# A change to a kernel

A Trainium2 kernel in raw Bass for eight cores. Each change is traced through the code before it is run; then its result is given, and at the end why.

## The inputs

From the reference program:

~~~python
D_MODEL = 1024
BATCH = 32
SEQ = 2048
DEPTH = 1
N_META = 16
D_CONV = D_MODEL
CONV_WIDTH = 3
GLA_HEADS = 4
DK = D_MODEL // 2
DV = D_MODEL
HEAD_K = DK // GLA_HEADS
HEAD_V = DV // GLA_HEADS
GATE_RANK = 16
GATE_NORMALIZER = 16.0
CHUNK = 64
EPS = 1e-6
IN_SPLITS = (D_CONV, D_CONV, D_CONV, D_CONV, DK, DK, DV, DV, GATE_RANK, GATE_RANK, D_MODEL, D_MODEL)
N_IN = sum(IN_SPLITS)
kernel_name = "hybrid_gated_shortconv_bigla_block"
def setup_inputs(seed: int = 0) -> dict:
    key = jax.random.key(seed)
    ks = jax.random.split(key, 16)
    nrm = lambda k, shape, scale: jax.random.normal(k, shape, jnp.float32) * scale
    return {
        "x": nrm(ks[0], (BATCH, SEQ, D_MODEL), 1.0),
        "meta_tokens": nrm(ks[1], (N_META, D_MODEL), 1.0),
        "norm_pre": 1.0 + nrm(ks[2], (DEPTH, D_MODEL), 0.05),
        "w_in": nrm(ks[3], (DEPTH, D_MODEL, N_IN), D_MODEL ** -0.5),
        "conv_w": nrm(ks[4], (DEPTH, CONV_WIDTH, D_CONV), CONV_WIDTH ** -0.5),
        "w_gate_fwd": nrm(ks[5], (DEPTH, GATE_RANK, DK), GATE_RANK ** -0.5),
        "b_gate_fwd": nrm(ks[6], (DEPTH, DK), 0.1),
        "w_gate_bwd": nrm(ks[7], (DEPTH, GATE_RANK, DK), GATE_RANK ** -0.5),
        "b_gate_bwd": nrm(ks[8], (DEPTH, DK), 0.1),
        "gla_norm": 1.0 + nrm(ks[9], (DEPTH, HEAD_V), 0.05),
        "w_out_conv": nrm(ks[10], (DEPTH, D_CONV, D_MODEL), D_CONV ** -0.5),
        "w_out_gla": nrm(ks[11], (DEPTH, DV, D_MODEL), DV ** -0.5),
        "w_merge_out": nrm(ks[12], (DEPTH, D_MODEL, D_MODEL), D_MODEL ** -0.5),
        "norm_post": 1.0 + nrm(ks[13], (DEPTH, D_MODEL), 0.05),
    }
~~~

## The kernel

This version passes the check below. Parts that the changes do not touch are left out, as marked.

~~~python
import numpy as np
import ml_dtypes
from contextlib import ExitStack
import concourse.bass as bass
import concourse.mybir as mybir
from concourse.bass_utils import run_bass_kernel_spmd
F32 = mybir.dt.float32
BF16 = mybir.dt.bfloat16
U16 = mybir.dt.uint16
AF = mybir.ActivationFunctionType
ALU = mybir.AluOpType
N_CORES = 8
# ... lines 13 to 15 left out
KB = 1024
# ... lines 17 to 49 left out
class Gauge:
    def __init__(self, name):
        self.name, self.waits, self.us, self.nbytes, self.func = name, [], 0.0, 0, None
    def wait_ge(self, unit, value):
        self.waits.append(unit)
    def follows(self, *unit):
        self.waits.append(unit)
    def then_inc(self, sem, n):
        return self
# ... lines 59 to 64 left out
    def transpose(self, out, in_, identity):
        return self.spend(0.056)
# ... lines 67 to 69 left out
        elif func in (AF.Silu, AF.Tanh):
# ... lines 71 to 102 left out
        self.engine, self.place, self.bank, self.before = {}, {}, {}, {}
    def add(self, unit, engines, rank):
        self.units.append((unit, engines, rank))
    def make(self, gauge_of):
        end, due, cands = {}, {}, {e: [] for e in self.order}
        after, missing, users = {}, {}, {}
# ... lines 109 to 140 left out
        for u, engines, _ in self.units:
# ... lines 142 to 222 left out
class Waiter:
    def __init__(self, e):
        self.e, self.seen = e, {}
    def wait_ge(self, sem, value):
        if self.seen.get(sem.name, 0) < value:
            self.e.wait_ge(sem, value)
            self.seen[sem.name] = value
    def follows(self, *unit):
        pass
def build_program(NB):
    nc = bass.Bass("TRN2", target_bir_lowering=False, dynamic_dma_scratch_size=2048)
    def din(name, shape, dt=F32):
        return nc.dram_tensor(name, list(shape), dt, kind="ExternalInput").ap()
# ... lines 236 to 255 left out
    REG = {}
# ... lines 257 to 260 left out
        REG[name] = sb(name, [128, size // 2], BF16)
    def at(region, off, n, dt=BF16, p=(0, 128)):
        size = 4 if dt == F32 else 2
        ap = REG[region][p[0]:p[1], off // 2:(off + n * size) // 2]
        return ap if dt == BF16 else ap.bitcast(dt)
# ... lines 266 to 268 left out
    ident = sb("ident", [128, 128], BF16)
# ... lines 270 to 283 left out
    CONST = {"gbias": (gbias[:], gbias_d), "gpre": (gpre[:], gpre_d), "ident": (ident[:], ident_d),
# ... lines 285 to 288 left out
    def onT(j, t, n):
# ... lines 290 to 316 left out
    def kin(s, h, d, a=0, n=1024):
        return at("GR", slot(s, h) + d * 2048 + a * 2, n)
# ... lines 319 to 332 left out
    def ktf(t, a, n):
        return at("KT" if t == 0 else "MT", a * 2, n)
    def ktb(t, a, n):
        return at("KT", KB + t * 512 + a * 2, n)
# ... lines 337 to 362 left out
    def sum_buf(b, hh, what, n, c, m=512):
        if what == "u" and not (b and hh):
            return at("GR", 32 * KB + "T1 T2 T3 T4".split().index(n) * 4096 + c * 1024, m)
# ... lines 366 to 368 left out
        if what == "o":
            return at("GR", off + (32 * KB if hh else 0), m) if b or not hh else at("OS", off, m)
        return at("OS" if what == "u" else "AT", off, m)
    def view(hh, what, c, s):
        if what == "u":
            return strips("uT", 2048, c, hh * 1024 + s * 512)
        if what == "o":
            return strips("onT", 2048, c, hh * 1024 + s * 512)
# ... lines 377 to 387 left out
    def part_buf(i, s):
        return at("ON" if i else "KT" if s else "TF", 0, 512, F32)
# ... lines 390 to 408 left out
    def mT(d, a, n):
        return at("GR", 16 * KB + d * 2048 + a * 2, n)
# ... lines 411 to 413 left out
    def xres(hh, il):
        i = il % NXR[hh]
        return at("ycT", i * 4096, 1024, F32) if hh else at("GR", 32 * KB + i * 4096, 1024, F32)
    def yout(hh, il):
        i = il % NY[hh]
        return at("OS", i * 4096, 1024, F32) if hh else at("GR", 40 * KB + i * 4096, 1024, F32)
# ... lines 420 to 434 left out
    LOADS = {"W1": [], "W2": [], "KT": []}
# ... lines 436 to 440 left out
        before = []
# ... lines 442 to 464 left out
    def reserve_groups(b, hh):
        for p in range(4):
            for g in range(4):
                x = group_no(g, p)
                reserve("W2", ("a", b, hh, g, p), (g, p), "a", 10 * KB if x % 2 else 0, 4096, ("s6", b, hh, g, p, "m6"), False)
                reserve("W2", ("b", b, hh, g, p), (g, p), "b", 7168 if x % 2 else 4096, 3072, ("s6", b, hh, g, p, "m3"), False)
    for b in range(NB):
# ... lines 472 to 486 left out
        for s in range(4):
            reserve("W2", ("v", b, s), ("v", s), "v", 10 * KB, 4096, ("v", b, s, 1, 3), b == 0)
# ... lines 489 to 515 left out
        return "wl", pool, LOADED[key]
    def w_whole(pool, n):
        blk, kind, off, size, _, _ = LOADS[pool][n]
        return at(pool, off, size // 2 if kind in "ab" else BLK_OFF[blk][1])
# ... lines 520 to 525 stand in the diff
        return "s6", b, hh, 2, 3, "m3"
    def y_last(b, hh):
        return "s6", b, hh, 1, 3, "m3"
    def o_last(b, hh):
        return "s6", b, hh, 3, 3, "m3"
    def half_before(b, s, h):
        return (b, s, 0) if h else (b, s - 1, 1) if s else (b - 1, 3, 1)
    def slot_free(b, s, h):
# ... lines 534 to 537 left out
        if not b:
            return [("sc", 0, 15)] if h or s else []
# ... lines 540 to 547 left out
    def banks_of(u):
        if u[0] in ("s6", "pg"):
            return 1 if u[-1] in ("m1", "m2", "m5") else 0
        return {"t7": 2, "g": 2, "mst": 1}.get(u[0], 1)
    def freed_by(u):
        k = u[0]
        if k == "s6":
            b, hh, g, p, m = u[1:]
            return {"m1": fin(b, hh, g, p, 1, 0), "m2": ("fo", b, hh, g, p, 0, 0), "m5": ("fo", b, hh, g, p, 0, 1)}[m]
# ... lines 557 to 564 stand in the diff
            return "bs", u[1], u[2], u[3], 0 if u[3] == 7 else 1
        return ({"mtr": "mev", "mlr": "mle", "mg": "mgx", "mk": "mke", "mktr": "mkt", "mv": "mve", "mst": "mse",
                 "lr": "lre", "g": "gx", "k": "ke", "q": "qe", "v": "ve", "S": "cpp", "O": "nm", "r": "rsl",
                 "cc": "cca", "cx": "cxm", "z": "zs", "cb": "cbm", "t7": "sc7"}[k],) + u[1:]
    plan = Plan(banks_of, freed_by)
    book = {"sems": None}
    def signal(u):
# ... lines 572 to 574 left out
        if k == "st" and plan.engine.get(u) == "sp":
            return "st", "d", u[2] % 4
        if k in ("ft",):
            return "ft", u[4] if u[1] else 0
        if k == "bt":
            return "bt", u[3] % 2
        if k == "ox":
            return "ox", u[3] % 2, u[4]
        if k == "wl":
            _, kind, off, _, first, _ = LOADS[u[1]][u[2]]
            return "wl", u[1], kind, off, "cast" if first else "dma"
        if k == "wb":
            _, kind, off, _, _, _ = LOADS[u[1]][u[2]]
# ... lines 588 to 595 left out
            return ("const", "tables") if u[1] in TABLES else u
        if k in ("sms", "xm"):
            return k, "sp"
# ... lines 599 to 605 stand in the diff
    NX = 18
    NTR = 16
    TABLES = ("smask", "convw", "maskb", "glag")
    DMAS = ("x", "ft", "bt", "ox", "wl", "wb", "pl", "ps", "ldx", "yst", "const", "woc", "wo", "tfi", "sms", "xm", "cwg")
    def done(*u):
        if book["sems"] is None:
            return u, 0
        return book["sems"][signal(u)], book["value"][u]
    def sig(*u):
        if book["sems"] is None:
            return None, 0
        return book["sems"][signal(u)], 16 if u[0] in DMAS or signal(u)[:2] == ("st", "d") else 1
    def halfway(engine):
        return (None, 0) if book["sems"] is None else (book["sems"]["halfway", engine], 1)
    def bank(*u):
        return bank_ap(plan.bank[u][0] if u in plan.bank else 0)
    def pair(*u):
        return psp[plan.bank[u][0] // 2 if u in plan.bank else 0]
    def bank_free(q, *u):
        for o in plan.before.get(u, ()):
            q.wait_ge(*done(*freed_by(o)))
    def tensor_program(e, q, order):
        def tokens(b, t, n):
            for i in range(t // 128, (t + n - 1) // 128 + 1):
                q.wait_ge(*done("st", b, i))
# ... lines 631 to 634 left out
        for u in order:
            kind, a = u[0], u[1:]
            bank_free(q, *u)
            if u in CHAIN:
                q.follows(*CHAIN[u])
            if kind == "stp":
                q.wait_ge(*done("sc", 0, a[0]))
                q.wait_ge(*done("const", "ident"))
                out = bank(*u).bitcast(BF16)
# ... lines 644 to 649 stand in the diff
                q.wait_ge(*done("const", "ident"))
                out = bank(*u).bitcast(BF16)
                for k in range(8):
                    last = e.transpose(out[:, k * 16:(k + 1) * 16], metau[:, k * 128:(k + 1) * 128], ident[0:16, 0:16])
# ... lines 654 to 672 left out
            elif kind == "mktr":
                q.wait_ge(*done("mkin", a[0]))
                e.transpose(bank(*u).bitcast(BF16)[0:16, 0:128], kinm, ident[:]).then_inc(*sig(*u))
# ... lines 676 to 686 left out
            elif kind == "lr":
# ... lines 688 to 690 left out
                if b:
                    q.follows("s6", b - 1, 1, 3, 3, "m7")
# ... lines 693 to 699 left out
            elif kind == "g":
# ... lines 701 to 703 left out
                if s or h:
                    q.follows("eq", *half_before(b, s, h), d)
# ... lines 706 to 710 left out
            elif kind in ("k", "q"):
# ... lines 712 to 714 left out
                if s or h:
                    q.follows(kind + "m", *half_before(b, s, h), 1)
                elif b:
                    q.follows(*((("s6", b - 1, 1, 3, 3, "m4"), o_last(b - 1, 1)) if kind == "k" else
                                (("t7", b - 1, 1, 0), ("t7", b - 1, 1, 1)))[blk])
                project(bank(*u), (kind, b, s), h * 1024 + blk * 512, 512).then_inc(*sig(*u))
            elif kind == "v":
                b, s, h, pr = a
                q.wait_ge(*done(*w_load(("v", b, s))))
                tokens(b, h * 1024 + pr * 256, 256)
                for f in slot_free(b, s, h):
                    q.follows(*f)
                if b and not s and not h:
                    q.follows("t7", b - 1, 1, 4 + pr)
                for z in range(2):
                    t = h * 1024 + (pr * 2 + z) * 128
                    for k in range(8):
                        last = e.matmul(bank(*u)[:, z * 256:(z + 1) * 256], lhsT=uT(k, t, 128), rhs=w_ap(("v", b, s), k * 256, 256),
                                        start=k == 0, stop=k == 7)
# ... lines 734 to 740 stand in the diff
                for z in range(1 if (h, pr) == (1, 3) else 2):
                    i = pr * 2 + z
                    last = e.matmul(bank(*u)[:, z * 256:(z + 1) * 256], lhsT=ktf(pr // 2 if b else 0, i % 4 * 128, 128),
                                    rhs=vbuf(s, h, i), start=True, stop=True)
                last.then_inc(*sig(*u))
            elif kind == "S":
                b, s, n = a
                h, n1 = int(n < 4), 7 - 2 * (n % 4)
                q.follows("P", b, s, 1, 3)
                if n >= 2:
                    q.follows("O", b, s, n - 2)
                for d in range(2):
                    q.wait_ge(*done("km", b, s, h, d))
                    q.wait_ge(*done("qm", b, s, h, d))
                for d in range(2):
                    for z in range(2):
                        c = (n1 - z) * 128
                        last = e.matmul(bank(*u)[:, d * 256 + z * 128:d * 256 + z * 128 + 128], lhsT=kin(s, h, d, c, 128),
                                        rhs=qin(s, h, d, c, 128), start=True, stop=True)
                last.then_inc(*sig(*u))
# ... lines 761 to 767 stand in the diff
                for z in range(1 if n == 7 else 2):
                    q.wait_ge(*done("ve", b, s, h, (n1 - z) // 2))
                    last = e.matmul(bank(*u)[:, z * 256:(z + 1) * 256], lhsT=ktb(n % 2, (1 - z) * 128, 128), rhs=vbuf(s, h, n1 - z),
                                    start=True, stop=True)
                last.then_inc(*sig(*u))
            elif kind == "O":
# ... lines 774 to 776 left out
                q.follows("Pb", b, s, n)
# ... lines 778 to 786 left out
                        q.wait_ge(*done("be", b, s, (n * 2 + z - 1) // 2, (z + 1) % 2))
                        last = e.matmul(out, lhsT=qin(s, h, 1, i * 128, 128), rhs=at("SB", (n * 2 + z) % 5 * 512, 256),
                                        start=False, stop=True)
                last.then_inc(*sig(*u))
# ... lines 791 to 797 stand in the diff
                b, hh, j, p = a
                c, n = CUTS[hh][p]
                q.wait_ge(*done(*w_load((kind, b, hh, j))))
# ... lines 801 to 808 left out
            elif kind in ("z", "cb"):
# ... lines 810 to 812 left out
                if kind == "cb":
                    q.follows("zm", b, hh, j, n)
                project(bank(*u), (kind, b, hh, j), hh * 1024 + n * 512, 512).then_inc(*sig(*u))
            elif kind == "s6":
                b, hh, g, p, m = a
                me = (b, hh, g, p)
                q.follows("P", b, 3, 1, 3)
# ... lines 820 to 830 left out
                src = "uyuo"[g]
                if what[0] == "T":
                    for c in (0, 1):
                        q.wait_ge(*done("t" + src, b, hh, c, "T1 T3 T2 T4".split().index(what)))
                elif src == "u":
                    tokens(b, hh * 1024, 1024)
                else:
                    for j in range(0, 4) if what[1] == "1" else range(4, 8):
                        n = int(what[2] == "2")
                        q.wait_ge(*(done(*conv_out(b, hh, j, n)) if src == "y" else done("rm", b, j, hh * 2 + n)))
                out = bank("s6", *me, "m2" if m == "m2" else "m5" if m in ("m5", "m3") else "m1")
                for c in range(4):
                    if what[0] == "B":
                        rhs = view(hh, src, 4 * (what[1] == "2") + c // 2 * 2, what[2] == "2")[:, c % 2, :]
                    elif what == "T3" and src != "u":
                        rhs = view(hh, src, c // 2 * 2, 1)[:, c % 2, :]
                    else:
                        rhs = sum_buf(b, hh, src, what, c)
# ... lines 849 to 892 left out
    def copy_to(e, out, in_, scale=None):
        if e is nc.scalar or e.__class__ is Gauge and e.name == "act":
            return e.activation(out=out, in_=in_, func=AF.Copy, scale=scale) if scale is not None else e.activation(out=out, in_=in_, func=AF.Copy)
        if scale is None:
            return e.tensor_copy(out=out, in_=in_)
        on_pool = e is nc.gpsimd or e.__class__ is Gauge and e.name == "pool"
        return e.tensor_scalar(out=out, in0=in_, scalar1=scale, scalar2=1.0 if on_pool else None, op0=ALU.mult,
                               op1=ALU.mult if on_pool else ALU.bypass)
    def evacuate(e, q, u):
        kind, a = u[0], u[1:]
        if kind == "st":
            _, i = a
# ... lines 905 to 910 stand in the diff
            if b:
                q.wait_ge(*done(*fin(b - 1, 1, 2, 3, 0, 1)))
            for g in range(4):
                last = copy_to(e, lr_rows(g, h), bank("lr", b, h)[32 * g:32 * g + 16, 0:512])
            last.then_inc(*sig(*u))
        elif kind in ("ke", "qe"):
# ... lines 917 to 919 left out
            if s or h:
                for d in range(2):
                    q.wait_ge(*done(me + "m", *half_before(b, s, h), d))
            elif b:
                q.wait_ge(*done(*y_last(b - 1, 1)))
                for i in (6, 7):
                    q.wait_ge(*done("st", b, i))
            out = kraw(blk * 512, 512) if me == "k" else qraw(blk * 512, 512)
            copy_to(e, out, bank(me, b, s, h, blk)[:, 0:512], None if me == "k" else 128.0 ** -0.5).then_inc(*sig(*u))
        elif kind == "ve":
            b, s, h, pr = a
            q.wait_ge(*done("v", b, s, h, pr))
            for f in slot_free(b, s, h):
                q.wait_ge(*done(*f))
            copy_to(e, vbuf(s, h, pr * 2, 512), bank("v", b, s, h, pr)[:, 0:512]).then_inc(*sig(*u))
        elif kind == "fe":
# ... lines 936 to 939 left out
            if t == 0:
                q.wait_ge(*done(*(("tfi", b, s) if b else ("mse", s))))
                copy_to(e, sf(s, h, i), tf(1)).then_inc(*sig(*u))
            else:
                q.wait_ge(*done("fs", b, s, (t - 1) // 8, (t - 1) % 8))
                q.wait_ge(*done("ek", b, s, (t - 1) // 8, 0))
                copy_to(e, sf(s, h, i), tf((t + 1) % 2), dc(s, (t - 1) // 8, 0, (t - 1) % 8)).then_inc(*sig(*u))
        elif kind == "be":
# ... lines 948 to 955 left out
            copy_to(e, at("SB", (t + 1) % 5 * 512, 256), tb((t + 1) % 2), dc(s, h, 1, n1 - z)).then_inc(*sig(*u))
        elif kind in ("tu", "ty", "to"):
            b, hh, c, n = a
            what, c2 = kind[1], 2 * c
            if n == 0 and kind == "tu":
                tokens = range(hh * 8, hh * 8 + 8)
                for i in tokens:
                    q.wait_ge(*done("st", b, i))
# ... lines 964 to 974 left out
            elif n == 0 and kind == "ty":
# ... lines 976 to 978 left out
                if hh:
                    q.wait_ge(*done(*y_last(b, 0)))
                    if b + 1 < NB:
                        for i in (6, 7):
                            q.wait_ge(*done("st", b + 1, i))
                else:
                    for d in range(2):
                        q.wait_ge(*done("qm", b, 3, 1, d))
                        q.wait_ge(*done("km", b, 3, 1, d))
            elif n == 0:
# ... lines 989 to 997 left out
                else:
                    q.wait_ge(*done("O", b, 3, 7))
                    if not b:
                        q.wait_ge(*done("sc", 0, 15))
# ... lines 1002 to 1019 left out
        elif kind == "zp":
# ... lines 1021 to 1023 left out
            q.wait_ge(*done("t2", *a))
# ... lines 1025 to 1045 left out
        elif kind in ("pc0", "pc5"):
            n, = a
            if kind == "pc0":
# ... lines 1049 to 1051 left out
                if n < 2:
                    q.wait_ge(*done("st", 0, 15))
                    q.wait_ge(*done("st", 0, 14))
                    q.wait_ge(*done("st", 0, 13))
                    q.wait_ge(*done("st", 0, 12))
                copy_to(e, prep_out(n, 2, 3), prep_raw(n, 0, 3)).then_inc(*sig(*u))
            else:
                q.wait_ge(*done("pc0", n))
                q.wait_ge(*done("pc3", n))
                copy_to(e, prep_out(n, 0, 2), prep_raw(n, 2, 2)).then_inc(*sig(*u))
# ... lines 1062 to 1068 left out
    def scalar_program(e, q, order):
        halves = []
        for u in order:
            kind, a = u[0], u[1:]
            if kind in ("sa", "msq"):
                if kind == "sa":
                    b, i = a
                    _, src, two = x_buf(b, i)
                    q.wait_ge(*done("x", b, i))
                    if b == 0:
                        q.follows("mtab")
                        if i >= 4:
                            q.wait_ge(*done("st", 0, i - 4))
                    elif i % 8 >= 2:
                        q.wait_ge(*done("st", b, i - 2))
# ... lines 1084 to 1086 left out
                else:
                    q.wait_ge(*done("xm"))
                    src, out, acc_ = metax, metau, stat_of("m", 0)[0:16, 0:1]
                e.activation(out=out, in_=src, func=AF.Square, scale=1.0 / 32.0, accum_out=acc_).then_inc(*sig(*u))
# ... lines 1091 to 1121 left out
            elif kind == "gx":
# ... lines 1123 to 1125 left out
                if s or h:
                    q.wait_ge(*done("ek", *half_before(b, s, h), d))
                    q.wait_ge(*done("eq", *half_before(b, s, h), d))
                elif b:
                    for i in (4, 5):
                        q.wait_ge(*done("sc", b, i))
# ... lines 1132 to 1137 left out
            elif kind == "ek":
# ... lines 1139 to 1146 left out
                e.activation(out=kin(s, h, d), in_=e1(d), func=AF.Exp, scale=1.0 / 16.0)
# ... lines 1148 to 1155 left out
            elif kind == "sm":
                b, s, n = a
                q.wait_ge(*done("S", b, s, n))
                pb, ps_, pn = (b, s, n - 2) if n >= 2 else (b, s - 1, n + 6) if s else (b - 1, 3, n + 6)
                if pb >= 0:
                    q.wait_ge(*done("sq", pb, ps_, pn))
# ... lines 1162 to 1174 left out
            elif kind == "rsl":
# ... lines 1176 to 1182 left out
                src = part_source(q, b, "r", j, n) if b and n >= 2 else bank("r", b, j, n)[:, 0:512]
                if not (b and n >= 2):
                    q.wait_ge(*done("r", b, j, n))
                e.activation(out=rs_buf(n % 2), in_=src, func=AF.Silu).then_inc(*sig(*u))
            elif kind == "gs":
                b, x, i, s = a
                q.wait_ge(*done("pg", b, x, {(0, 0): "m1", (0, 1): "m6", (1, 1): "m7"}[(i, s)]))
                if x:
# ... lines 1191 to 1198 stand in the diff
                    q.wait_ge(*done(*fin(b, 0, 3, 3, 0, 0)))
                e.activation(out=part_buf(i, s), in_=bank("pg", b, x, "m1"), func=AF.Copy).then_inc(*sig(*u))
            elif kind == "cca":
# ... lines 1202 to 1222 left out
            elif kind == "zs":
# ... lines 1224 to 1228 left out
                src = part_source(q, b, "z", j, n) if paired(b, hh, j) else bank("z", *a)[:, 0:512]
                if not paired(b, hh, j):
                    q.wait_ge(*done("z", *a))
                e.activation(out=szb(n), in_=src, func=AF.Silu).then_inc(*sig(*u))
# ... lines 1233 to 1238 left out
            elif kind == "th":
                b, hh, g, p, i, s = a
                me = (b, hh, g, p)
                if (i, s) == (1, 0):
                    q.wait_ge(*done("s6", *me, "m4"))
                    src = bank("s6", *me, "m1")
                else:
                    q.wait_ge(*done("fo", *a))
                    src = quarter(hh, g, i, s)
                if (i, s) in ((1, 0), (0, 1)):
                    merge_free(q, b, hh, g, p, i, s)
                e.activation(out=acc(g, i, s), in_=src, func=AF.Tanh, scale=0.5).then_inc(*sig(*u))
# ... lines 1251 to 1279 left out
    def merge_free(q, b, hh, g, p, i, s):
# ... lines 1281 to 1288 left out
        for n in range(2):
            if g < 2 and s == 0:
                q.wait_ge(*done(*conv_out(*conv_before(b, 8 + c[2], 1), n)))
            elif g < 2:
                q.wait_ge(*done("t2", *c, n))
# ... lines 1294 to 1298 left out
    def quarter_free(q, b, hh, g, p, i, s):
# ... lines 1300 to 1307 left out
        elif g in GATE:
# ... lines 1309 to 1322 left out
        elif hh:
            if s == 1 and i == 0:
                q.wait_ge(*done("P", b, 3, 1, 3))
# ... lines 1326 to 1333 stand in the diff
                if not b:
                    q.wait_ge(*done("wb", "W1", LOADED[key]))
    def vector_program(e, q, order):
        def scaled(out, in0, scalar, in1, op0, op1):
            return e.scalar_tensor_tensor(out=out, in0=in0, scalar=scalar, in1=in1, op0=op0, op1=op1)
        for u in order:
# ... lines 1340 to 1343 left out
            elif kind == "sc":
                b, i = a
                _, src, two = x_buf(b, i)
                q.wait_ge(*done("sb", b, i))
                q.wait_ge(*done("const", "gpre"))
                if b or i:
                    q.follows("sc", b if i else b - 1, i - 1 if i else 15)
                scaled(split(us_buf(b, i), two), src, stat_of("x", i)[:, 2:3], split(gpre[:], two), ALU.mult, ALU.mult).then_inc(*sig(*u))
# ... lines 1352 to 1394 left out
            elif kind in ("km", "qm"):
                b, s, h, d = a
                k = kind == "km"
# ... lines 1398 to 1400 left out
                out = (kin if k else qin)(s, h, d)
                e.tensor_tensor(out=out, in0=out, in1=kraw() if k else qraw(), op=ALU.mult).then_inc(*sig(*u))
            elif kind == "fs":
                b, s, h, i = a
                t = h * 8 + i
                add = bank("P", b, s, h, i // 2)[:, i % 2 * 256:i % 2 * 256 + 256]
                q.wait_ge(*done("P", b, s, h, i // 2))
# ... lines 1408 to 1419 left out
            elif kind == "bs":
# ... lines 1421 to 1423 left out
                add = bank("Pb", b, s, n)[:, z * 256:(z + 1) * 256]
                q.wait_ge(*done("Pb", b, s, n))
# ... lines 1426 to 1451 left out
            elif kind == "nm":
                b, s, n = a
                q.wait_ge(*done("rs", b, s, n))
# ... lines 1455 to 1462 stand in the diff
                    last = scaled(at("ON", n % 2 * KB + (1 - z) * 512, 256), bank("O", b, s, n)[:, z * 256:(z + 1) * 256],
                                  stat_of("o", n)[:, 2 + z:3 + z], glag[:], ALU.mult, ALU.mult)
                last.then_inc(*sig(*u))
            elif kind == "rm":
# ... lines 1467 to 1474 stand in the diff
                c, n = CUTS[hh][p]
                q.wait_ge(*done("cx", *a))
                q.wait_ge(*done("cca", *a))
# ... lines 1478 to 1481 left out
                if old:
                    q.wait_ge(*done("ed", *old))
                    for m in range(2):
                        q.wait_ge(*done("t2", *old, m))
# ... lines 1486 to 1489 left out
            elif kind in ("t0", "t2"):
# ... lines 1491 to 1495 left out
                else:
                    q.wait_ge(*done("t0", *a))
                scaled(tcb(n), pv(j, x + n * 512, 512), convw[:, j, x:x + 1], tcb(n), ALU.mult, ALU.add).then_inc(*sig(*u))
            elif kind == "cbm":
# ... lines 1500 to 1502 left out
                if hh and j < 2:
                    for i in (12, 13, 14, 15):
                        q.wait_ge(*done("st", b, i))
# ... lines 1506 to 1511 left out
                elif j >= 6:
                    for i in range(8, 16):
                        q.wait_ge(*done("st", 0, i))
                e.tensor_tensor(out=yc(hh, j, n * 512, 512), in0=bank("cb", *a)[:, 0:512], in1=tcb(n), op=ALU.mult).then_inc(*sig(*u))
            elif kind == "gf":
# ... lines 1517 to 1519 left out
                src = bank("pg", b, x, "m2" if (i, s) == (0, 0) else "m5")
                e.tensor_tensor(out=part_buf(i, s), in0=src, in1=part_buf(i, s), op=ALU.add).then_inc(*sig(*u))
            elif kind == "fo":
# ... lines 1523 to 1526 left out
                src = bank("s6", *me, "m2" if (i, s) == (0, 0) else "m5")
                e.tensor_tensor(out=quarter(hh, g, i, s), in0=src, in1=quarter(hh, g, i, s), op=ALU.add).then_inc(*sig(*u))
            elif kind == "si":
                b, hh, g, p, i, s = a
                me = (b, hh, g, p)
                if (i, s) == (1, 0):
                    q.wait_ge(*done("s6", *me, "m4"))
                    src = bank("s6", *me, "m1")
                else:
                    q.wait_ge(*done("fo", *a))
                    src = quarter(hh, g, i, s)
                q.wait_ge(*done("th", b, hh, g - 1, p, i, s))
                scaled(acc(g, i, s), acc(g, i, s), 1.0, src, ALU.add, ALU.mult).then_inc(*sig(*u))
# ... lines 1540 to 1551 left out
    def gpsimd_program(e, q, order):
# ... lines 1553 to 1559 left out
        for u in order:
# ... lines 1561 to 1563 left out
            elif kind == "cwg":
                q.follows("wl", "W2", LOADED["cc", 0, 0, 0])
# ... lines 1566 to 1572 left out
            elif kind == "woc":
                d, = a
                q.follows("z", 0, 0, d, 1)
# ... lines 1576 to 1596 left out
            elif kind == "ed":
# ... lines 1598 to 1602 left out
                if old:
                    for m in range(2):
                        q.wait_ge(*done("t2", *old, m))
# ... lines 1606 to 1614 left out
            elif kind == "zm":
                b, hh, j, n = a
                q.wait_ge(*done("t2", *a))
# ... lines 1618 to 1650 left out
    def sync_program(e, q, order):
        for u in order:
            kind, a = u[0], u[1:]
            if kind == "const":
                dst, src = CONST[a[0]]
# ... lines 1656 to 1659 left out
                e.dma_start(out=dst, in_=src).then_inc(*sig(*u))
# ... lines 1661 to 1663 left out
            elif kind == "x":
                b, i = a
                n, dst, two = x_buf(b, i)
                src = x_d[b, i * 128:(i + 1) * 128, :]
# ... lines 1668 to 1673 left out
                elif x_before(b, i) is not None:
                    q.wait_ge(*done("sc", b, x_before(b, i)))
# ... lines 1676 to 1678 left out
                e.dma_start(out=dst, in_=split(src, two)).then_inc(*sig(*u))
            elif kind == "st":
                b, i = a
                q.wait_ge(*done("sc", b, i))
# ... lines 1683 to 1686 left out
            elif kind == "wl":
# ... lines 1688 to 1704 left out
                else:
                    q.wait_ge(*done("wb", *FIRST[blk]))
                    if pool == "KT":
                        q.wait_ge(*done("P", n + 1, 3, 1, 3))
                        q.wait_ge(*done("Pb", n + 1, 3, 7))
# ... lines 1710 to 1718 left out
            elif kind == "wo":
# ... lines 1720 to 1723 left out
                if b:
                    q.follows(*(("cx", b, 1, 2, 1), ("pg", b, 0, "m1"), ("pg", b, 0, "m6"), ("pg", b, 1, "m1"))[z])
                e.dma_start(out=at("GR", z * 4096, 2048), in_=wsrc(wsc_d, ("wo", 0))[:, z * 2048:(z + 1) * 2048]).then_inc(*sig(*u))
            elif kind == "pl":
# ... lines 1728 to 1731 left out
                else:
                    q.follows("z", 0, 0, 0, 1)
# ... lines 1734 to 1754 left out
            elif kind == "ft":
                b, s, h, g = a
                q.wait_ge(*done("km", b, s, h, 0))
                old = half_before(b, s, h)
                if not b and g:
                    q.wait_ge(*done("P", b, s, h, 1))
                elif old[0] >= 0:
                    q.wait_ge(*done("P", *old, 2 * g + 1 if b and old[0] else 3))
                if b and not s and not h:
                    q.wait_ge(*done(*fin(b - 1, 1, 3, 3, 0, 1)))
                dst = ktf(g if b else 0, 0, 512)
                e.dma_start(out=dst.rearrange("p (c t) -> p c t", t=128), in_=kin(s, h, 0, g * 512, 512), transpose=True).then_inc(*sig(*u))
            elif kind == "bt":
                b, s, n = a
                h, n0 = int(n < 4), 6 - 2 * (n % 4)
                q.wait_ge(*done("km", b, s, h, 1))
                pb, ps_, pn = (b, s, n - 2) if n >= 2 else (b, s - 1, n + 6) if s else (b - 1, 3, n + 6)
                if pb >= 0:
                    q.wait_ge(*done("Pb", pb, ps_, pn))
                if b and not s and n < 2:
                    q.wait_ge(*done(*fin(b - 1, 1, 3, 3, 0, 1)))
                q.follows("P", b, s, 1, 3)
                e.dma_start(out=ktb(n % 2, 0, 256).rearrange("p (c t) -> p c t", t=128), in_=kin(s, h, 1, n0 * 128, 256),
                            transpose=True).then_inc(*sig(*u))
            elif kind == "ox":
                b, s, n, z = a
                q.wait_ge(*done("nm", b, s, n))
                q.wait_ge(*done("sc", b, 15))
# ... lines 1783 to 1785 left out
                full = REG["onT"][:, :].rearrange("p (k t) -> p k t", t=2048)
                e.dma_start(out=full[:, s * 2:s * 2 + 2, t:t + 128], in_=at("ON", n % 2 * KB + z * 512, 256), transpose=True).then_inc(*sig(*u))
# ... lines 1788 to 1807 left out
    PE, ACT, DVE, POOL, SP = ("pe",), ("act",), ("dve",), ("pool",), ("sp",)
    AD, VP, AVP = ("act", "dve"), ("dve", "pool"), ("act", "dve", "pool")
    (R_META, R_FT, R_BT, R_OX, R_O, R_EV, R_B, R_NM, R_RS, R_T7, R_SUM, R_CONV, R_X, R_F2, R_F1, R_PREP, R_D1, R_D2) = range(18)
    R_LOAD = R_META
    CHAIN = {}
    dense = [("st", 0, 7)]
    def add(engines, rank, *u):
        plan.add(u, engines, rank)
    def add_stage0(b):
        for i in range(16):
            add(SP, R_X, "x", b, i)
            add(ACT, R_X, "sa", b, i)
            add(POOL, R_X, "sb", b, i)
            add(DVE, R_X, "sc", b, i)
            if b or i >= NTR:
                add(SP, R_X, "st", b, i)
            else:
                add(PE, R_X, "stp", i)
                add(AD, R_EV, "st", b, i)
    def add_meta():
# ... lines 1828 to 1830 left out
        add(PE, R_META, "mtr")
        add(DVE, R_META, "mev")
        add(PE, R_META, "mlr")
        add(ACT, R_META, "mle")
        for s in range(4):
            add(PE, R_META, "mg", s)
# ... lines 1837 to 1840 left out
            add(PE, R_META, "mk", s)
            add(DVE, R_META, "mke", s)
            add(DVE, R_META, "mkin", s)
            add(PE, R_META, "mktr", s)
            add(DVE, R_META, "mkt", s)
            add(PE, R_META, "mv", s)
            add(ACT, R_META, "mve", s)
            add(PE, R_META, "mst", s)
            add(DVE, R_META, "mse", s)
            add(SP, R_META, "sms", s)
    def add_heads(b):
        for s in range(4):
            for h in range(2):
                if not s:
                    add(PE, R_D1, "lr", b, h)
                    add(AD, R_EV, "lre", b, h)
                for d in range(2):
                    add(PE, R_F1, "g", b, s, h, d)
# ... lines 1859 to 1862 left out
                for d in range(2):
                    add(ACT, R_F1, "ek", b, s, h, d)
                    add(DVE, R_F1, "km", b, s, h, d)
# ... lines 1866 to 1868 left out
                for k in ("k", "q"):
                    for blk in range(2):
                        add(PE, R_D1, k, b, s, h, blk)
                        add(AD, R_EV, k + "e", b, s, h, blk)
                for pr in range(4):
                    add(PE, R_D1, "v", b, s, h, pr)
                    add(AD, R_EV, "ve", b, s, h, pr)
# ... lines 1876 to 1882 stand in the diff
                        add(AVP if b else AD, R_F2, "fe", b, s, h, i)
                        if (h, i) != (1, 7):
                            add(DVE, R_F2, "fs", b, s, h, i)
            for n in range(8):
# ... lines 1887 to 1893 stand in the diff
                    add(AVP if b else AD, R_B, "be", b, s, n, z)
                add(PE, R_O, "O", b, s, n)
# ... lines 1896 to 1903 stand in the diff
            add(ACT, R_CONV, "t1", b, hh, j, n)
            add(DVE, R_CONV, "t0", b, hh, j, n)
            add(DVE, R_CONV, "t2", b, hh, j, n)
# ... lines 1907 to 1909 left out
    def add_dense(rank, u):
        kind = u[0]
        add(PE, rank, *u)
# ... lines 1913 to 1927 left out
        elif kind == "t7":
            b, hh, il = u[1:]
            add(SP, R_T7, "ldx", b, hh, il)
# ... lines 1931 to 1934 left out
            add(SP, R_T7, "yst", b, hh, il)
# ... lines 1936 to 1948 left out
    def add_stage6(b, hh):
# ... lines 1950 to 1955 left out
        for c in range(2):
            for n in range(4):
                add(VP, R_SUM, "to", b, hh, c, n)
# ... lines 1959 to 2037 left out
    add(SP, R_META, "x", 0, 0)
    add(SP, R_META, "const", "gpre")
    add(SP, R_META, "const", "ident")
    add(SP, R_META, "const", "gbias")
    add(POOL, R_META, "cst")
    add(ACT, R_META, "mtab")
    add(SP, R_META, "xm")
    add(POOL, R_META, "cwg")
    for c in ("smask", "convw", "maskb", "glag", "gpost"):
        add(SP, R_X, "const", c)
    add(DVE, R_META, "ngb")
    add_stage0(0)
    plan.units = [v for i, v in enumerate(plan.units) if v[0] != ("x", 0, 0) or not i]
    add_meta()
    for pool in ("W1", "W2", "KT"):
        for n, (_, _, _, _, first, _) in enumerate(LOADS[pool]):
            add(POOL if first else SP, R_LOAD, "wl", pool, n)
            if first:
                add(SP, R_LOAD, "wb", pool, n)
    for n in range(32):
        add(SP, R_PREP, "pl", n)
# ... lines 2059 to 2096 left out
    for engine in ("pe", "act", "dve", "pool", "sp"):
# ... lines 2098 to 2108 left out
    sems = {s: es.enter_context(nc.semaphore("s_" + "_".join(str(x) for x in s))) for s in names}
    book["sems"], book["value"] = sems, value
    with nc.Block() as block:
        @block.tensor
        def _(e):
            tensor_program(e, Waiter(e), plan.order["pe"])
        @block.scalar
        def _(e):
            scalar_program(e, Waiter(e), plan.order["act"])
        @block.vector
        def _(e):
            vector_program(e, Waiter(e), plan.order["dve"])
        @block.gpsimd
        def _(e):
            gpsimd_program(e, Waiter(e), plan.order["pool"])
        @block.sync
        def _(e):
# ... lines 2126 to 2198 left out
~~~

## The check

Each version is built for the chip and then run in the instruction-level simulator with its race detector on. The run must end, and the outputs must be finite and agree with the reference within bounds. A version can fail by a data race, a semaphore race, a deadlock, NaN or inf, wrong values, a read of memory that it has not written, or a refusal by the build. The simulator fills memory that was never written with NaN and refuses most reads of bytes that still belong to an earlier tile.

## Change 1, to the kernel above

~~~diff
--- before.py
+++ after.py
@@ -520,6 +520,12 @@
     FIRST = {LOADS[p][n][0]: (p, n) for p in ("W1", "W2") for n in range(len(LOADS[p])) if LOADS[p][n][4]}
     AFTER_QUARTERS = {LOADED[key]: b for b in range(NB) for key in
                       ((("cc", b, 1, 3), ("cx", b, 1, 3)) if b else (("k", 1, 0), ("q", 1, 0)) if NB > 1 else ())}
+    TURNED = ("ox", "bt", "ft")
+    TURN = {"stp": "st", "oxp": "oxe", "btp": "bte", "ftp": "fte"}
+    def turn(k, b, *a):
+        if not b and k in TURNED:
+            return [(k + "e", b) + a]
+        return [("ox", b) + a + (z,) for z in range(2)] if k == "ox" else [(k, b) + a]
     def fin(b, hh, g, p, i, s):
         return ("th" if g in GATE else "si", b, hh, g, p, i, s)
     def u_last(b, hh):
@@ -557,8 +563,8 @@
         if k == "pg":
             b, x, m = u[1:]
             return {"m1": part_use(b, x, 1, 0), "m2": ("gf", b, x, 0, 0), "m5": ("gf", b, x, 0, 1)}[m]
-        if k == "stp":
-            return "st", 0, u[1]
+        if k in TURN:
+            return (TURN[k],) + (u[1:] if k != "stp" else (0,) + u[1:])
         if k == "P":
             return "fs", u[1], u[2], u[3], 2 * u[4] + (0 if u[3:] == (1, 3) else 1)
         if k == "Pb":
@@ -599,7 +605,8 @@
         if k[0] == "m":
             return "meta", plan.engine.get(u)
         return {"pc0": "pc", "pc1": "pc", "pc2": "pc", "pc3": "pc", "pc4": "pc", "pc5": "pc", "ad": "merge", "ad7": "merge", "tu": "sums", "ty": "sums",
-                "to": "sums", "t0": "taps", "t2": "taps"}.get(k, k), plan.engine.get(u)
+                "to": "sums", "t0": "taps", "t2": "taps", "st": "turned", "stp": "turn",
+                "oxp": "turn", "btp": "turn", "ftp": "turn", "oxe": "turned", "bte": "turned", "fte": "turned"}.get(k, k), plan.engine.get(u)
     EARLY = {("W1", LOADED["q", 0, 0]): 0, ("W1", LOADED["k", 0, 0]): 1, ("W2", LOADED["cc", 0, 0, 0]): 2,
              ("W2", LOADED["cx", 0, 0, 0]): 3, ("W1", LOADED["lr", 0, 0]): 4, ("W2", LOADED["v", 0, 0]): 5,
              ("W2", LOADED["z", 0, 0, 0]): 6, ("W2", LOADED["cc", 0, 0, 1]): 7, ("W2", LOADED["cx", 0, 0, 1]): 7}
@@ -644,6 +651,32 @@
                 us = us_buf(0, a[0])
                 for k in range(8):
                     last = e.transpose(out[:, k * 128:(k + 1) * 128], us[:, k * 128:(k + 1) * 128], ident[:])
+                last.then_inc(*sig(*u))
+            elif kind == "oxp":
+                _, s, n = a
+                q.wait_ge(*done("nm", 0, s, n))
+                out = bank(*u).bitcast(BF16)
+                for z in range(2):
+                    for c in range(2):
+                        last = e.transpose(out[:, c * 256 + z * 128:c * 256 + z * 128 + 128],
+                                           at("ON", n % 2 * KB + z * 512 + c * 256, 128), ident[:])
+                last.then_inc(*sig(*u))
+            elif kind in ("btp", "ftp"):
+                out = bank(*u).bitcast(BF16)
+                if kind == "btp":
+                    _, s, n = a
+                    q.wait_ge(*done("km", 0, s, int(n < 4), 1))
+                    q.follows("P", 0, s, 1, 3)
+                    if n > 1 or s:
+                        q.follows("Pb", 0, s if n > 1 else s - 1, (n - 2) % 8)
+                else:
+                    _, s, h, g = a
+                    q.wait_ge(*done("km", 0, s, h, 0))
+                    if g or h or s:
+                        q.follows("P", 0, *((s, h) if g else half_before(0, s, h)[1:]), 1 if g else 3)
+                for c in range(2 if kind == "btp" else 4):
+                    src = kin(s, int(n < 4), 1, (6 - 2 * (n % 4) + c) * 128, 128) if kind == "btp" else kin(s, h, 0, (g * 4 + c) * 128, 128)
+                    last = e.transpose(out[:, c * 128:(c + 1) * 128], src, ident[:])
                 last.then_inc(*sig(*u))
             elif kind == "mtr":
                 q.wait_ge(*done("msc"))
@@ -734,7 +767,7 @@
                 last.then_inc(*sig(*u))
             elif kind == "P":
                 b, s, h, pr = a
-                q.wait_ge(*done("ft", b, s, h, pr // 2))
+                q.wait_ge(*done(*turn("ft", b, s, h, pr // 2)[0]))
                 q.wait_ge(*done("ve", b, s, h, pr))
                 if h or pr > 1:
                     q.follows("fs", b, s, h if pr > 1 else 0, (2 * pr - 3) % 8)
@@ -761,7 +794,7 @@
             elif kind == "Pb":
                 b, s, n = a
                 h, n1 = int(n < 4), 7 - 2 * (n % 4)
-                q.wait_ge(*done("bt", b, s, n))
+                q.wait_ge(*done(*turn("bt", b, s, n)[0]))
                 q.follows("S", b, s, n)
                 if n:
                     q.follows("O", b, s, n - 1)
@@ -791,7 +824,7 @@
             elif kind == "r":
                 b, j, n = a
                 q.wait_ge(*done(*w_load(("r", b, j))))
-                q.follows("ox", b, j // 2, 7, 1)
+                q.follows(*turn("ox", b, j // 2, 7)[-1])
                 tokens(b, n * 512, 512)
                 project(bank(*u), ("r", b, j), n * 512, 512).then_inc(*sig(*u))
             elif kind in ("cc", "cx"):
@@ -905,6 +938,28 @@
             q.wait_ge(*done("stp", i))
             dst = REG["uT"][:, :].rearrange("p (k t) -> p k t", k=8)[:, :, i * 128:(i + 1) * 128]
             copy_to(e, dst, bank("stp", i).bitcast(BF16)[:, 0:1024].rearrange("p (k t) -> p k t", k=8)).then_inc(*sig(*u))
+        elif kind == "oxe":
+            _, s, n = a
+            q.wait_ge(*done("oxp", *a))
+            q.wait_ge(*done("sc", 0, 15))
+            t = int(n < 4) * 1024 + (6 - 2 * (n % 4)) * 128
+            full = REG["onT"][:, :].rearrange("p (k t) -> p k t", t=2048)
+            copy_to(e, full[:, s * 2:s * 2 + 2, t:t + 256],
+                    bank("oxp", *a).bitcast(BF16)[:, 0:512].rearrange("p (k t) -> p k t", k=2)).then_inc(*sig(*u))
+        elif kind == "bte":
+            _, s, n = a
+            q.wait_ge(*done("btp", *a))
+            if n > 1 or s:
+                q.wait_ge(*done("Pb", 0, s if n > 1 else s - 1, (n - 2) % 8))
+            copy_to(e, ktb(n % 2, 0, 256), bank("btp", *a).bitcast(BF16)[:, 0:256]).then_inc(*sig(*u))
+        elif kind == "fte":
+            _, s, h, g = a
+            q.wait_ge(*done("ftp", *a))
+            if g:
+                q.wait_ge(*done("P", 0, s, h, 1))
+            elif h or s:
+                q.wait_ge(*done("P", *half_before(0, s, h), 3))
+            copy_to(e, ktf(0, 0, 512), bank("ftp", *a).bitcast(BF16)[:, 0:512]).then_inc(*sig(*u))
         elif kind == "lre":
             b, h = a
             q.wait_ge(*done("lr", b, h))
@@ -1191,8 +1246,8 @@
                     q.wait_ge(*done(*part_use(b, x - 1, i, s)))
                 elif i:
                     for n in (6, 7):
-                        for z in range(2):
-                            q.wait_ge(*done("ox", b, 3, n, z))
+                        for x in turn("ox", b, 3, n):
+                            q.wait_ge(*done(*x))
                 elif s:
                     q.wait_ge(*done("cx", b, 1, 2, 1))
                 else:
@@ -1326,8 +1381,8 @@
                 q.wait_ge(*done("Pb", b, 3, 7))
             else:
                 for n in (6, 7):
-                    for z in range(2):
-                        q.wait_ge(*done("ox", b, 3, n, z))
+                    for x in turn("ox", b, 3, n):
+                        q.wait_ge(*done(*x))
         else:
             for key in (("q", b, 2), ("k", b, 3)):
                 q.wait_ge(*done(*key, 1, 1))
@@ -1455,8 +1510,8 @@
                 q.wait_ge(*done("const", "glag"))
                 pb, ps_, pn = (b, s, n - 2) if n >= 2 else (b, s - 1, n + 6) if s else (b - 1, 3, n + 6)
                 if pb >= 0:
-                    for z in range(2):
-                        q.wait_ge(*done("ox", pb, ps_, pn, z))
+                    for x in turn("ox", pb, ps_, pn) if pb or "ox" not in TURNED else [("oxp", 0, ps_, pn)]:
+                        q.wait_ge(*done(*x))
                 if s == 0 and n < 2 and b:
                     q.wait_ge(*done(*fin(b - 1, 1, 3, 3, 1, 1)))
                 for z in range(2):
@@ -1467,8 +1522,8 @@
                 b, j, n = a
                 q.wait_ge(*done("rsl", *a))
                 for i in (0, 1, 2, 3):
-                    for z in range(2):
-                        q.wait_ge(*done("ox", b, j // 2, i + (0 if n >= 2 else 4), z))
+                    for x in turn("ox", b, j // 2, i + (0 if n >= 2 else 4)):
+                        q.wait_ge(*done(*x))
                 e.tensor_tensor(out=onT(j, n * 512, 512), in0=onT(j, n * 512, 512), in1=rs_buf(n % 2), op=ALU.mult).then_inc(*sig(*u))
             elif kind == "cxm":
                 b, hh, j, p = a
@@ -1876,7 +1931,11 @@
                 if not h and b:
                     add(SP, R_FT, "tfi", b, s)
                 for g in range(2):
-                    add(SP, R_FT, "ft", b, s, h, g)
+                    if not b and "ft" in TURNED:
+                        add(PE, R_FT, "ftp", b, s, h, g)
+                        add(AD, R_FT, "fte", b, s, h, g)
+                    else:
+                        add(SP, R_FT, "ft", b, s, h, g)
                 for pr in range(4):
                     add(PE, R_F2, "P", b, s, h, pr)
                     for i in (2 * pr, 2 * pr + 1):
@@ -1887,7 +1946,11 @@
                 add(PE, R_B, "S", b, s, n)
                 add(ACT, R_B, "sm", b, s, n)
                 add(DVE, R_B, "cpp", b, s, n)
-                add(SP, R_BT, "bt", b, s, n)
+                if not b and "bt" in TURNED:
+                    add(PE, R_BT, "btp", b, s, n)
+                    add(AD, R_BT, "bte", b, s, n)
+                else:
+                    add(SP, R_BT, "bt", b, s, n)
                 add(PE, R_B, "Pb", b, s, n)
                 for z in range(1 if n == 7 else 2):
                     add(DVE, R_B, "bs", b, s, n, z)
@@ -1896,8 +1959,12 @@
                 add(ACT, R_O, "sq", b, s, n)
                 add(POOL, R_RS, "rs", b, s, n)
                 add(DVE, R_NM, "nm", b, s, n)
-                for z in range(2):
-                    add(SP, R_OX, "ox", b, s, n, z)
+                if not b and "ox" in TURNED:
+                    add(PE, R_OX, "oxp", b, s, n)
+                    add(AD, R_OX, "oxe", b, s, n)
+                else:
+                    for z in range(2):
+                        add(SP, R_OX, "ox", b, s, n, z)
     def add_conv(b, hh, j):
         add(POOL, R_CONV, "ed", b, hh, j)
         for n in range(2):
~~~

### Trace

1. The diff, hunk by hunk.
- `TURNED`, `TURN`, `turn()`: for batch 0 the name `ox`/`bt`/`ft` becomes `oxe`/`bte`/`fte`; later batches keep the DMA names, and `ox` expands to z=0,1.
- `freed_by`: the bank of `stp`, `oxp`, `btp`, `ftp` is freed by its evacuation.
- `signal`: PE transposes share `turn`, evacuations share `turned`, one per engine; `st` off SP joins `turned`.
- `tensor_program`: new transposes from ON and the GR slots into one PSUM bank; `P`, `Pb`, `r` follow renamed units.
- `evacuate`: new copies into onT and KT.
- `gs`, `quarter_free`, `nm`, `rm`: loops over z become `for x in turn(...)`.
- `add_heads`: batch 0 gets PE and ACT/DVE units instead of SP units.

2. Names and semaphores. `("oxp",0,s,n)` maps to `("oxe",0,s,n)`, `("ftp",0,s,h,g)` to `("fte",0,s,h,g)`, and `("stp",i)` to `("st",0,i)`. The new kinds are not in `DMAS`, so `sig` gives 1. An `st` on SP still returns `"st","d",u[2] % 4` earlier and still counts 16. Sharing one counter between kinds is keyed by `plan.engine.get(u)`, so each counter has a single incrementing engine. ACT and DVE queues are strict FIFO, and matmuls complete in program order according to the Trainium skill's TensorE page. A wait on a cumulative count is therefore met by one set of increments.

3. `oxp`/`oxe` layout. `nm` writes `ON` at `n % 2 * KB + (1 - z) * 512`, 256 bf16. For n=0, z=1 is chunk 6 and sits at offset 0. `oxp` reads `z * 512 + c * 256`, 128 elements: bytes 0, 256, 512, 768, which exactly fill the 1 KiB slot. Output columns `c*256 + z*128` end at 512 bf16, or 1024 bytes, inside one 2 KiB bank. `oxe` writes `t:t+256` with t=1024+768 for n=0 and t=0 for n=7. For c the two k rows are `s*2` and `s*2+1`. The layout agrees. Each transposed piece is 128 contiguous 2-byte elements, an even count starting on a 4-byte boundary, so the PSUM page's pairing rule leaves every element at its address.

4. Does `nm` overwrite ON too soon, since it waits for `oxp` rather than `oxe`? Once the PE transpose has completed, ON has been read; the data is in PSUM. The wait `[("oxp", 0, ps_, pn)]` also covers b=1, s=0, where pb=0. That is enough.

5. `ftp`/`fte`. For (s,h,g)=(0,0,0) there is no predecessor in `ftp`. `fte` at g=1 waits `P(0,s,h,1)`, which was the last reader of the first 1 KiB in KT; at g=0 it waits P 3 of the half before. Width is 4×128 bf16 = 1 KiB from KT offset 0. `P` waits `done(*turn("ft", ...)[0])`, that is `fte`. For `bte`, n=2 waits `Pb(0,s,0)`; n=0 with s=1 waits `Pb(0,0,6)`, since (0-2)%8 = 6. Destination `KB + n%2*512`, 512 bytes, stays disjoint from ktf. Source chunks for n=7 are 6-2*3=0 and 1, matching the DMA form. Nothing collides here.

6. PSUM legality: `stp` uses the same form, bf16 bitcast out from bf16 in with `ident[:]`. ACT and DVE may read bf16 from PSUM and write SBUF. `bank_free` makes the next tenant wait for the `TURN` evacuation. Legal.

7. `rm` for b=0 waits `oxe(0, j//2, i+0 or 4)`; for b≥1 it waits both `ox`. In `rm`, `b, j, n = a` and x is not read afterwards. In `nm` and `quarter_free` the printed lines after the loop do not read x either.

8. `gs` is different. It unpacks `b, x, i, s = a`, and here x names the part: the wait is `done("pg", b, x, ...)`. The branch is `if x: ... elif i: for n in (6, 7): for x in turn("ox", b, 3, n): ...`. Is x read after the loop? Yes: `e.activation(out=part_buf(i, s), in_=bank("pg", b, x, "m1"), func=AF.Copy)`. The loop variable replaces the part index.

9. By hand, for b=1, x=0, (i,s)=(1,1): the wait on `("pg",1,0,"m7")` comes first with the right x. x is 0, so the `elif i` arm runs. n=6 gives x=("ox",1,3,6,0), then (…,6,1); n=7 ends with x=("ox",1,3,7,1). The key passed to `bank` is `("pg", 1, ("ox",1,3,7,1), "m1")`. Does that raise an error? `bank_ap(plan.bank[u][0] if u in plan.bank else 0)`: the key is not in the plan, so bank 0 is returned silently. For x=1 the first arm runs and x survives; (0,0) and (0,1) also survive. The add lines for `gs` are left out, but the dict entry `(1, 1): "m7"` and the `elif i` arm exist for this unit, and `wo` names `("pg", b, 0, "m1")` for b≥1.

10. What does ACT meet in bank 0? Its wait for `m7` orders earlier PE writes before the read. Yet the next tenant of bank 0 waits only for `freed_by` of that bank's planned earlier tenants, a list that omits this ACT read. A PE write into bank 0 after `m7`, or a VectorE read of that bank's real tenant, thus has no printed ordering against the activation. The PSUM page says any two different engines on one bank and quadrant collide, reads with reads included. If scheduling incidentally ordered them, `part_buf(1,1)` would hold another tenant's numbers, and `gf`-style sums would carry them into the output. Only if the planner put this `pg` in bank 0 would it be harmless; the bank assignment is not printed, and the unit recurs for each later batch.

11. Weighing. The transposes, copies and counters close. The shadowed x makes ACT read bank 0 in place of its own bank. The wrong operand is certain unless the planned bank is 0; the unordered access against that bank's busy tenants should be reported before outputs are compared, with wrong values as the alternative. Forecast: a data race on PSUM bank 0.

Verdict before the run: it fails with a data race (chance of passing: 6 in 100).

### Result

The version failed with a data race.

~~~text
PsumBankConflict: PSUM bank conflict (core 0): Activation READ(ps0) and the earlier PE WRITE(ps0) both use PSUM bank 0, partitions 0-31, and nothing orders them: the earlier instruction is PE instruction #7192 and engine Activation is only synchronized with PE instructions through #7176.
Prior Instruction I-8858 :  PE Matmult out=[dt.float32@ps0_set:[[1024, 128], [1, 512]]] in=[dt.bfloat16@sb_uT_set+15872:[[16384, 128], [1, 512]], dt.bfloat16@sb_W1_set+1920:[[3072, 128], [1, 128]]] start_tensor_calc=False stop_tensor_calc=True tile_size=(128, 128) tile_position=(0, 0)  update:S[s_cx_pe]++1
Current Instruction I-22615 : ACT Activation out=[dt.float32@sb_ON_set:[[512, 128], [1, 512]]] in=[dt.float32@ps0_set:[[1024, 128], [1, 512]], 0, 1, 0] func=ActivationFunctionType.Copy  update:S[s_gs_act]++1
~~~

## Trying a fix

Steps 8 to 10 found this fault: in `gs` the loop variable `x` replaces the part index, so `bank("pg", b, x, "m1")` misses the plan and gives bank 0. That is `ps0` in the Activation read counted on `s_gs_act`, against PE instruction #7192 counted on `s_cx_pe`. The loops in `nm`, `rm` and `quarter_free` rebind no printed name that is read later.

~~~diff
--- before.py
+++ after.py
@@ -1247,6 +1247,6 @@
                 elif i:
                     for n in (6, 7):
-                        for x in turn("ox", b, 3, n):
-                            q.wait_ge(*done(*x))
+                        for o in turn("ox", b, 3, n):
+                            q.wait_ge(*done(*o))
                 elif s:
                     q.wait_ge(*done("cx", b, 1, 2, 1))
~~~

With `o` as the loop variable, `x` stays 0 and `bank("pg", b, x, "m1")` finds the planned bank, whose producer is waited for and whose next tenant waits for the part's use. The waits themselves are unchanged, and no space or count is added. What remains is a second fault hidden by the first, in the batch 0 transposes or in the shared counters `turn` and `turned`; the trace found those closed, so passing is likely. Chance of passing: 88 in 100.

The patched version passed the check.

The passing run confirms that the copy in `gs` now reads a bank ordered with its writers; it does not show which bank, and the patched version was not run on a chip. The patch cures the fault and gives up nothing: every wait and every transpose of the change stays. That the next tenant waits for the part's use rests in part on `part_use`, whose body is left out. The printed lines show no other place to mend.

## Why change 1 failed

A Python `for` loop rebinds its variable in the whole function, and the name keeps its last value after the loop. Before the change the wait looped over `z`, a name that `gs` does not unpack, so the part index reached `bank` intact. The fallback `if u in plan.bank else 0` then turned a wrong key into a legal bank instead of an error at build time.

The wait on the `pg` unit was made earlier with the right index. It orders PE's work up to that unit, but nothing that PE writes to bank 0 later.

A chip would go wrong too: the PSUM page of the Trainium skill says that accesses by two engines to one bank and quadrant at once raise `PSUM_COLLISION`, and even without overlap the copy takes another tenant's numbers. Not run on a chip.

The trace in hindsight. The forecast was right, and by the true cause; steps 8 and 9 decided it. Step 10's doubt over the planner's choice of bank is settled by the two runs together: bank 0 held a `cx` matmul's output, unordered with the activation, and the patch, whose waits are the same, could pass only if the planned bank is not 0. The alternative, wrong values, was not reached in this run. Step 9 inferred from the dict entry that the (1,1) unit exists; the write into `sb_ON_set` confirms it. Step 7's reading of `nm`, `rm` and `quarter_free` agrees with the last run, since the patched version keeps `x` as the loop variable there and passes.

To carry over. When a change rewrites a wait loop with a new loop variable, check whether the enclosing branch unpacked that name and reads it afterwards, above all where a lookup falls back to a default instead of raising.
